# Hybrid layer: causal latent attention, spatial gating, output projection and LayerNorm

A Trainium2 kernel in Tile, and a series of changes to it. Each change is traced through the code, then its result is given.

Phase 1 runs twice over 1024 tokens: it keeps `x` as rounded and residual parts in `xbuf` (`xv`), and produces the gating products, the latent `ckv`, and the rotated queries, which go through DRAM. Phase 2 walks eight heads in blocks of 512 queries: `score` makes transposed scores on the PE, ScalarE takes the exponential, and `ph` and `pl` hold its rounded and residual parts. `pv`, four steps behind, accumulates into `a_ps` and `b_ps`; the softmax denominator is a row of `b_ps` plus, for `qt > 0`, the partition sums of the GpSimd accumulator `acc`. `xbuf` and `ring` are reused by hand, for `xv`, then `vt`, `q1` and keys, then the projection operands `mo`. Every access to these tiles is tracked, so a write waits for reads that the code issues earlier, and a read gets what the code wrote last.

## The inputs

The reference program's inputs, by name, type and shape:

~~~text
x: float32 [1, 2048, 1024]
positions: int32 [1, 2048]
w_in: float32 [1024, 2464]
q_norm_g: float32 [256]
w_uq: float32 [256, 768]
kv_norm_g: float32 [128]
w_ukv: float32 [128, 1024]
sgu_norm_g: float32 [512]
sgu_norm_b: float32 [512]
w_spatial: float32 [8, 128, 128]
b_spatial: float32 [8, 128]
w_out: float32 [1024, 1024]
ln_g: float32 [1024]
ln_b: float32 [1024]
~~~

## The kernel

This version passes the check below. Parts that the changes do not touch are left out, as marked.

~~~python
import math
from contextlib import ExitStack
import concourse.bass as bass
import concourse.tile as tile
from concourse import bass_utils, mybir
from concourse.masks import make_identity
from concourse._compat import with_exitstack
F32 = mybir.dt.float32
F32R = mybir.dt.float32r
BF16 = mybir.dt.bfloat16
I32 = mybir.dt.int32
AF = mybir.ActivationFunctionType
ALU = mybir.AluOpType
AX = mybir.AxisListType
P = 128
S = 2048
D = 1024
KT = D // P
H = 8
NOPE, ROPE, DV = 64, 32, 64
DQK = NOPE + ROPE
QL, KVL = 256, 128
GW = 512
NB = S // P
NT = S // 512
EPS = 1e-5
ALPHA = 2.0 ** 0.25
SCALE = 1.0 / math.sqrt(DQK)
NEG = -1e30
RND = 12582912.0
INV_FREQ = [1.0, 0.5623413324356079, 0.3162277638912201, 0.17782793939113617,
# ... lines 32 to 35 left out
def _inv_two_pi_parts(n):
    from fractions import Fraction
    rest = Fraction(15915494309189533576888376337251436203445964574046, 10 ** 50)
    parts = []
    for _ in range(n):
        e = math.floor(math.log2(float(rest)))
        q = Fraction(2) ** (e - 10)
        k = int(rest / q)
        parts.append(float(k * q))
        rest -= k * q
    return parts
@with_exitstack
def hybrid_layer_kernel(ctx: ExitStack, tc: tile.TileContext, xT, x, pos, w_feat, w_v, w_c,
                        w_uq, w_uk, w_uv, g_c, sgu_g, sgu_b, w_spT, b_sp,
                        w_out, ln_g, ln_b, out):
    nc = tc.nc
    act, dve, pool, pe, sp = nc.scalar, nc.vector, nc.gpsimd, nc.tensor, nc.sync
    PSUM = bass.MemoryType.PSUM
    def block_order(qt):
        diag, n, order = [4 * qt, 4 * qt + 1, 4 * qt + 2], 4 * qt // 3, []
        for i in range(3):
            order += range(i * n, (i + 1) * n if i < 2 else 4 * qt)
            order.append(diag[i])
        return order
    SLAG, VLAG, CLAG = 2, 3, 2
    SKEW = 4
    YSTART = 6
    VLATE, VSTEP = 12, 2
    DEFER = 6
    sb = ctx.enter_context(tc.tile_pool(name="sb", bufs=1))
    dram = ctx.enter_context(tc.tile_pool(name="dram", bufs=1, space=bass.MemoryType.DRAM))
    ps_a = ctx.enter_context(tc.tile_pool(name="ps_a", bufs=4, space=PSUM))
    ps_b = ctx.enter_context(tc.tile_pool(name="ps_b", bufs=2, space=PSUM))
    ps_c = ctx.enter_context(tc.tile_pool(name="ps_c", bufs=2, space=PSUM))
    za_d = dram.tile([4, P, S], F32, name="za_d")
    ob_d = dram.tile([4, P, S], F32, name="ob_d")
    oa_d = dram.tile([4, P, S], F32, name="oa_d")
    qn_d = dram.tile([2, 4, P, S], F32, name="qn_d")
    qr_d = dram.tile([2, 2, P, S], F32, name="qr_d")
    kr_d = dram.tile([2, ROPE, S], F32, name="kr_d")
    l_d = dram.tile([H, NT, 512], F32, name="l_d")
    r_d = dram.tile([H, NT, 512], F32, name="r_d")
    h_d = dram.tile([4, P, D], F32, name="h_d")
    def f(ap):
        return ap.bitcast(F32)
    def sub(eng, out_, a, b):
        eng.tensor_tensor(out=out_, in0=a, in1=b, op=ALU.subtract)
    def bank_a():
        return ps_a.tile([P, 512], F32, name="bank_a")
    def bank_b():
        return ps_b.tile([P, 512], F32, name="bank_b")
    def bank_c():
        return ps_c.tile([P, 512], F32, name="bank_c")
    def newton(y, v, t):
        dve.tensor_tensor(out=t, in0=y, in1=y, op=ALU.mult)
        dve.scalar_tensor_tensor(out=t, in0=t, scalar=-0.5, in1=v, op0=ALU.mult, op1=ALU.mult)
        dve.scalar_tensor_tensor(out=y, in0=t, scalar=1.5, in1=y, op0=ALU.add, op1=ALU.mult)
    def rsqrt(y, v, t):
        yi, ti = y.bitcast(I32), t.bitcast(I32)
        dve.tensor_scalar(out=ti, in0=v.bitcast(I32), scalar1=1, scalar2=None,
                          op0=ALU.logical_shift_right)
        dve.tensor_scalar(out=yi, in0=ti, scalar1=-1.0, scalar2=float(0x5F3759DF),
                          op0=ALU.mult, op1=ALU.add)
        for _ in range(3):
            newton(y, v, t)
    ident = sb.tile([P, P], F32, name="ident")
    ident16 = sb.tile([P, P], BF16, name="ident16")
    mask16 = sb.tile([P, 3, P], BF16, name="mask16")
    zo = sb.tile([P, 192], F32R, name="zo")
    ckv = sb.tile([P, 2, S], F32R, name="ckv")
    cos_t = sb.tile([P, NB, 16], F32, name="cos_t")
    sin_t = sb.tile([P, NB, 16], F32, name="sin_t")
    ring = sb.tile([P, 6 * 2048], F32R, name="ring")
    xbuf = sb.tile([P, 4 * 4096], F32R, name="xbuf")
    def area16(shape, dt, name):
        return sb.tile(shape, dt, name=name, tag="area16")
    def area12(shape, name):
        return sb.tile(shape, F32R, name=name, tag="area12")
    def raw2k(shape):
        return sb.tile(shape, F32, name="raw", tag="raw", bufs=5)
    def consts_early():
        make_identity(nc, ident)
        make_identity(nc, ident16)
        pool.memset(mask16, 0.0)
        pool.memset(mask16[:, 0, :], NEG)
        pool.affine_select(out=mask16[:, 1, :], in_=mask16[:, 1, :], pattern=[[1, P]],
                           compare_op=ALU.is_ge, fill=NEG, base=0, channel_multiplier=-1)
        pool.affine_select(out=mask16[:, 2, :], in_=mask16[:, 2, :], pattern=[[-1, P]],
                           compare_op=ALU.is_ge, fill=NEG, base=0, channel_multiplier=1)
        pool.memset(f(zo[:, 0:64]), 0.0)
        pool.memset(f(zo[:, 64:128]), 1.0)
        pool.memset(f(zo[:, 128:192]), 0.0)
    pools = {}
    att = {"ph": [xbuf[:, 10240 + i * 512:10752 + i * 512] for i in range(4)]}
    def t2_tile(shape, dt, name, bufs):
        return pools["t2"].tile(shape, dt, name=name, tag=name, bufs=bufs)
    def load_kv_w():
        wkv = att["wkv"] = area12([P, 2, 2, 512], "wkv")
        for i, src in enumerate((w_uk, w_uv)):
            raw = raw2k([P, 512])
            sp.dma_start(out=raw, in_=src)
            act.copy(out=wkv[:, i, 0], in_=raw)
            sub(dve, wkv[:, i, 1], raw, f(wkv[:, i, 0]))
    kt = [ring[0:DQK + 1, i * 4096:(i + 1) * 4096].rearrange("p (c s) -> p c s", c=2) for i in range(3)]
    q1 = xbuf[0:DQK + 1, 12288:16384].rearrange("p (c s) -> p c s", c=2)
    zo_ = [zo[:, 0:128], zo[:, 64:192]]
    def qs_(h):
        return q1 if h % 2 else att["q0"][0:DQK + 1]
    def q_alloc():
        att["q0"] = area16([P, 2, S], F32R, "q0")
    vt = xbuf[:, 0:NB * 640].rearrange("p (g b n) -> p b g n", b=NB, g=2)
    vt5 = xbuf[:, 0:NB * 640].rearrange("p (g b c d) -> p b g c d", b=NB, g=2, d=64)
    def kslot(h):
        return kt[h % 3]
    def k_init(i):
        for c in range(2):
            sp.dma_start(out=f(kt[i][NOPE:DQK, c, :]), in_=kr_d[c])
        pool.memset(f(kt[i][DQK:DQK + 1, 0, :]), 1.0)
    def v_init(b):
        pool.memset(f(vt[:, b, :, 128:192]), 1.0)
    def k_unit(pr_, st):
        ss = slice(st * 512, (st + 1) * 512)
        cs = slice(pr_ * P, (pr_ + 1) * P)
        xps = bank_c()
        for i, (w, c) in enumerate(((0, 0), (1, 0), (0, 1))):
            pe.matmul(xps, att["wkv"][:, 0, w, cs], ckv[:, c, ss], start=(i == 0), stop=(i == 2))
        for e in range(2):
            k_ = kslot(2 * pr_ + e)
            rows = slice(64 * e, 64 * e + 64)
            act.copy(out=k_[0:64, 0, ss], in_=xps[rows])
            sub(dve, k_[0:64, 1, ss], xps[rows], f(k_[0:64, 0, ss]))
    def v_unit(g, b):
        bs = slice(b * P, (b + 1) * P)
        cs = slice(g * 256, (g + 1) * 256)
        xps = bank_c()
        for i, (c, w) in enumerate(((0, 0), (0, 1), (1, 0))):
            pe.matmul(xps[:, :256], ckv[:, c, bs], att["wkv"][:, 1, w, cs], start=(i == 0), stop=(i == 2))
        src = xps[:, 0:256].rearrange("p (g e d) -> p g e d", g=2, d=64)
        hi = vt[:, b, :, 64:320].rearrange("p g (e d) -> p g e d", e=2)[:, :, :, 0:64]
        lo = vt5[:, b, :, 0:5:4, :]
        act.copy(out=hi, in_=src)
        sub(dve, lo, src, f(hi))
    def q_load(h, cols=slice(0, S)):
        qn, qr = 64 * (h % 2), 32 * (h % 4)
        for rows, src in ((slice(0, NOPE), qn_d[:, h // 2, qn:qn + 64]), (slice(NOPE, DQK), qr_d[:, h // 4, qr:qr + 32])):
            sp.dma_start(out=f(qs_(h)[rows, :, cols]), in_=src.rearrange("c p s -> p c s")[:, :, cols])
    mx = {}
    def max_chunks(qb):
        end = (qb + 1) * P
        bounds = list(range(0, end, 512))
        if len(bounds) > 1 and end - bounds[-1] < 256:
            bounds[-1] -= 128
        return [(lo, bounds[c + 1] if c + 1 < len(bounds) else max(end, 256)) for c, lo in enumerate(bounds)]
    def max_unit(h, qb, c):
        if h not in mx:
            mx[h] = sb.tile([P, NB, 4], F32, name="mxt", tag="mxt", bufs=2)
# ... lines 192 to 195 left out
        lo, hi = ch[c]
        last = c + 1 == len(ch)
        xps = bank_c()
        pe.matmul(xps[:, :hi - lo], q_[0:DQK, 0, qb * P:end], k_[0:DQK, 0, lo:hi], start=True, stop=not last)
        if last:
            m0 = end - P - lo
            pe.matmul(xps[:, m0:m0 + P], ident16, mask16[:, 2, :], start=False, stop=True)
        dve.tensor_reduce(out=mx[h][:, qb, c:c + 1], in_=xps[:, :min(hi, end) - lo], axis=AX.X, op=ALU.max)
    def m_finish(h, qt=None):
        n = NB if qt is None else 4
        b0 = 0 if qt is None else 4 * qt
        mm_ = sb.tile([P, NB], F32, name="mrow", tag="mrow", bufs=2)
        dve.tensor_reduce(out=mm_[:, 0:n], in_=mx[h][:, b0:b0 + n], axis=AX.X, op=ALU.max)
        xps = bank_c()
        pe.transpose(xps[0:n, 0:P], mm_[:, 0:n], ident)
        ms = sb.tile([NB, P], F32R, name="mst", tag="mst", bufs=2)
        act.mul(out=ms[0:n], in_=xps[0:n, 0:P], mul=-1.0)
        sp.dma_start(out=f(qs_(h)[DQK:DQK + 1, 0, b0 * P:(b0 + n) * P]), in_=f(ms[0:n]))
    def max_units(h, qt):
        u = [(lambda qb=qb, c=c: max_unit(h, qb, c)) for qb in range(4 * qt, 4 * qt + 4)
             for c in range(len(max_chunks(qb)))]
        return u + [lambda: m_finish(h, qt)]
    def prep(h):
        u = [lambda: q_load(h)]
        if h % 2 == 0:
            u += [(lambda st=st: k_unit(h // 2, st)) for st in range(NT)]
        for qt in range(NT):
            u += max_units(h, qt)
        return u
    def v_units(g):
        return [(lambda b=b: v_unit(g, b)) for b in range(NB)]
    pair = {}
    def finish(h, qt, a_ps, b_ps):
        pr_, e = divmod(h, 2)
        own, oth = slice(64 * e, 64 * e + 64), slice(64 - 64 * e, 128 - 64 * e)
        ts = slice(qt * 512, (qt + 1) * 512)
        if e == 0:
            pair[qt] = t2_tile([P, 512], F32, "opair", 4)
        o_ = pair[qt]
        bsb = t2_tile([P, 512], F32, "bsb", 2)
        act.copy(out=o_[own], in_=a_ps[oth])
        act.copy(out=bsb, in_=b_ps)
        sp.dma_start(out=l_d[h, qt:qt + 1, :], in_=bsb[64 - 64 * e:65 - 64 * e, :])
        dve.tensor_tensor(out=o_[own], in0=a_ps[own], in1=o_[own], op=ALU.add)
        pool.tensor_tensor(out=o_[own], in0=o_[own], in1=bsb[own], op=ALU.add)
        return lambda acc: finish2(h, qt, o_, acc)
    def finish2(h, qt, o_, acc):
        pr_, e = divmod(h, 2)
        ts = slice(qt * 512, (qt + 1) * 512)
        lc = sb.tile([P, 2, 4], F32, name="lc", tag="lc", bufs=3)
        sp.dma_start(out=lc[:, 0], in_=l_d[h, qt].rearrange("(p c) -> p c", c=4))
        if acc is not None:
            aps = bank_c()
            ac = acc.rearrange("p (q c) -> p c q", c=4)
            for c in range(4):
                pe.matmul(aps[:, c:c + 1], ac[:, c], f(zo[:, 64:65]), start=True, stop=True)
            dve.tensor_tensor(out=lc[:, 0], in0=lc[:, 0], in1=aps[:, 0:4], op=ALU.add)
        dve.reciprocal(lc[:, 1], lc[:, 0])
# ... lines 254 to 264 left out
    def tick():
        for d in deferred:
            d[0] -= 1
        while deferred and deferred[0][0] <= 0:
            deferred.pop(0)[1]()
    def main_units(h):
        q_, k_ = qs_(h), kslot(h)
        e, g = h % 2, (h % 4) // 2
        units = []
        for qt in range(NT):
            nblk = 4 * qt + 4
            st_ = {}
            def scores(j, o_, c0, w, qt=qt):
                qs = slice(qt * 512 + c0, qt * 512 + c0 + w)
                js = slice(j * P, (j + 1) * P)
                d = j - 4 * qt
                pe.matmul(o_, k_[0:DQK + 1, 0, js], q_[0:DQK + 1, 0, qs], start=True, stop=False)
                pe.matmul(o_, k_[0:DQK, 1, js], q_[0:DQK, 0, qs], start=False, stop=False)
                pe.matmul(o_, k_[0:DQK, 0, js], q_[0:DQK, 1, qs], start=False, stop=(d < 0))
                if d >= 0:
                    m = mask16[:, 1, :] if d < 3 else mask16[:, 0:2, :]
                    pe.matmul(o_[:, 0:P if d < 3 else 2 * P], ident16, m, start=False, stop=True)
            def score(j, qt=qt, st_=st_, scores=scores):
                d = j - 4 * qt
                c0 = P if d == 1 else 0
                sps = bank_a()
                o_ = sps[:, c0:512]
                if d < 2:
                    scores(j, o_, c0, 512 - c0)
                else:
                    scores(j, sps[:, 0:256], 256, 256)
                    scores(j + 1, sps[:, 256:512], 256, 256)
                n_ = att["n"] = att.get("n", -1) + 1
                if n_ < 2:
                    att["ph"].append(t2_tile([P, 512], F32R, f"ph{n_}", 1))
                ph = att["ph"][n_ % 6]
                pl = t2_tile([P, 512], F32R, "pl", 5)
                act.activation(out=o_, in_=o_, func=AF.Exp, scale=SCALE)
                act.copy(out=ph[:, c0:512], in_=o_)
                sub(dve, pl[:, c0:512], o_, f(ph[:, c0:512]))
                st_[j] = (ph, pl)
                if qt > 0:
                    if d < 2:
                        parts = [(slice(c0, 512), ph[:, c0:512])]
                    else:
                        parts = [(slice(256, 512), ph[:, i * 256:i * 256 + 256]) for i in range(2)]
                    for cs, p_ in parts:
                        if 'p0' not in st_:
                            st_['p0'] = ph
                        elif 'acc' not in st_:
                            st_['acc'] = t2_tile([P, 512], F32, "acc", 2)
                            pool.tensor_tensor(out=st_['acc'], in0=f(st_['p0']), in1=f(p_), op=ALU.add)
                        else:
                            pool.tensor_tensor(out=st_['acc'][:, cs], in0=st_['acc'][:, cs], in1=f(p_), op=ALU.add)
            def pv(j, qt=qt, st_=st_):
                d = j - 4 * qt
                if 'a' not in st_:
                    st_['a'], st_['b'] = bank_b(), bank_b()
                    st_['left'] = 4 * qt + 4
                a_ps, b_ps = st_['a'], st_['b']
                ph, pl = st_.pop(j)
                if d < 2:
                    c0 = P if d == 1 else 0
                    parts = [(j, slice(c0, 512), slice(c0, 512))]
                else:
                    parts = [(j + i, slice(256, 512), slice(256 * i, 256 * i + 256)) for i in range(2)]
                for jj, cs, ps in parts:
                    v_ = vt[:, jj, g]
                    first, last = st_['left'] == 4 * qt + 4, st_['left'] == 1
                    st_['left'] -= 1
                    va, vb = (v_[:, 0:128], v_[:, 64:192]) if e == 0 else (v_[:, 192:320], v_[:, 128:256])
                    pe.matmul(a_ps[:, cs], va, ph[:, ps], start=first, stop=last)
                    pe.matmul(b_ps[:, cs], vb, pl[:, ps], start=first, stop=last and qt > 0)
                    if qt == 0:
                        pe.matmul(b_ps[:, cs], zo_[e], ph[:, ps], start=False, stop=last)
                if last:
                    rest = finish(h, qt, a_ps, b_ps)
                    deferred.append([DEFER, lambda: rest(st_.get('acc'))])
            units += [(score, j, pv) for j in block_order(qt)]
        seq = []
        for i in range(len(units) + SKEW):
            def u(i=i):
                tick()
                if i < len(units):
                    units[i][0](units[i][1])
                if i >= SKEW:
                    units[i - SKEW][2](units[i - SKEW][1])
            seq.append(u)
        return seq
    with ExitStack() as ph1:
        c1 = ph1.enter_context(tc.tile_pool(name="c1", bufs=1))
        tp = ph1.enter_context(tc.tile_pool(name="tp", bufs=1))
        wr = ring.rearrange("p (s c k n) -> p s c k n", s=6, c=2, k=KT)
        wr_h, wr_l = wr[:, :, 0], wr[:, :, 1]
        xv = xbuf.rearrange("p (t c k n) -> p t c k n", t=2, c=2, k=KT)
        def tmp(shape, dt=F32, name="tmp"):
            return tp.tile(shape, dt, name=name, tag="tmp2k", bufs=12)
        def small(shape, name, bufs=3):
            return tp.tile(shape, F32, name=name, tag=name, bufs=bufs)
        def load_w(slot, src):
            for q in range(2):
                ks = slice(4 * q, 4 * q + 4)
                raw = raw2k([P, 4, P])
                sp.dma_start(out=raw, in_=src[:, ks, :])
                act.copy(out=wr_h[:, slot, ks, :], in_=raw)
                sub(pool, wr_l[:, slot, ks, :], raw, f(wr_h[:, slot, ks, :]))
        def load_wide(k, src, n, eng):
            raw = raw2k([P, 4, n])
            sp.dma_start(out=raw, in_=src[:, k, :].rearrange("p (s n) -> p s n", n=n))
            act.copy(out=wr_h[:, 0:4, k, :n], in_=raw)
            sub(eng, wr_l[:, 0:4, k, :n], raw, f(wr_h[:, 0:4, k, :n]))
        def load_x(st, k):
            t = st % 2
            raw = raw2k([P, 512])
            sp.dma_start(out=raw, in_=xT[k * P:(k + 1) * P, st * 512:(st + 1) * 512])
            act.copy(out=xv[:, t, 0, k], in_=raw)
            sub(dve, xv[:, t, 1, k], raw, f(xv[:, t, 0, k]))
        gc_bc = c1.tile([P, QL + KVL], F32, name="gc_bc")
        sg_bc = c1.tile([P, GW], F32, name="sg_bc")
        sb_bc = c1.tile([P, GW], F32, name="sb_bc")
        bsp_bc = c1.tile([P, 4, P], F32, name="bsp_bc")
        def bcast(dst, src, n):
            sp.dma_start(out=dst, in_=src.rearrange("(o n) -> o n", o=1).broadcast_to([n, src.shape[0]]))
        def load_consts():
            bcast(sg_bc, sgu_g, P)
            bcast(sb_bc, sgu_b, P)
            for e in range(2):
                sp.dma_start(out=bsp_bc[64 * e:64 * e + 64], in_=b_sp[e:e + 1].broadcast_to([64, 4, P]))
            bcast(gc_bc, g_c, P)
        def load_spatial():
            wsp = area12([P, 2, H, P], "wsp")
            for hh in range(2):
                hs = slice(4 * hh, 4 * hh + 4)
                raw = raw2k([P, 4, P])
                sp.dma_start(out=raw, in_=w_spT[:, hs, :])
                for j in range(4):
                    pool.affine_select(out=raw[:, j, :], in_=raw[:, j, :], pattern=[[1, P]],
                                       compare_op=ALU.is_ge, fill=0.0, base=0, channel_multiplier=-1)
                act.copy(out=wsp[:, 0, hs, :], in_=raw)
                sub(pool, wsp[:, 1, hs, :], raw, f(wsp[:, 0, hs, :]))
            return wsp
        def load_uq():
            uq = area12([P, 2, 2, 768], "uq")
            for k in range(2):
                for c0, n in ((0, 512), (512, 256)):
                    raw = raw2k([P, n])
                    sp.dma_start(out=raw, in_=w_uq[:, k, c0:c0 + n])
                    act.copy(out=uq[:, 0, k, c0:c0 + n], in_=raw)
                    sub(dve, uq[:, 1, k, c0:c0 + n], raw, f(uq[:, 0, k, c0:c0 + n]))
            return uq
        def rope_units():
            pr = tmp([NB, P, 2], name="pr").bitcast(I32)
            sp.dma_start(out=pr, in_=pos.bitcast(I32).rearrange("(b p two) -> b p two", p=P, two=2))
            pf = tmp([NB, P], name="pf")
            dve.tensor_copy(pf, pr[:, :, 0])
            pps = bank_c()
            pe.transpose(pps[:, 0:NB], pf, ident[0:NB, 0:NB])
            blk = [tmp([P, 2, NB, 16], name=f"rope{i}") for i in range(3)]
            ang, a_l = blk[0][:, 0], blk[0][:, 1]
            acc, t = blk[1][:, 0], blk[1][:, 1]
            r, pc = blk[2][:, 0], blk[2][:, 1, 0]
            dve.tensor_copy(pc, pps[:, 0:NB])
            for i in range(16):
                dve.tensor_scalar(out=ang[:, :, i], in0=pc, scalar1=INV_FREQ[i], scalar2=None, op0=ALU.mult)
            a_hr = tmp([P, NB, 16], F32R, name="rope_h")
            dve.tensor_copy(a_hr, ang)
            a_h = f(a_hr)
            sub(dve, a_l, ang, a_h)
            dve.memset(acc, 0.0)
            def near(dst, src, unit):
                dve.tensor_scalar(out=r, in0=src, scalar1=1.0 / unit, scalar2=RND, op0=ALU.mult, op1=ALU.add)
                dve.tensor_scalar(out=r, in0=r, scalar1=RND, scalar2=unit, op0=ALU.subtract, op1=ALU.mult)
                sub(dve, dst, src, r)
            def term(a, part, top):
                dve.tensor_scalar(out=t, in0=a, scalar1=part, scalar2=None, op0=ALU.mult)
                if top > 20:
                    near(t, t, 2048.0)
                if top > -2:
                    near(t, t, 1.0)
                dve.tensor_tensor(out=acc, in0=acc, in1=t, op=ALU.add)
            def last():
                near(t, acc, 1.0)
                dve.tensor_scalar(out=acc, in0=t, scalar1=0.25, scalar2=None, op0=ALU.add)
                near(acc, acc, 1.0)
                act.activation(out=sin_t, in_=t, func=AF.Sin, scale=2.0 * math.pi)
                act.activation(out=cos_t, in_=acc, func=AF.Sin, scale=2.0 * math.pi)
            units = []
            for a, lim in ((a_h, 28), (a_l, 16)):
                for i, part in enumerate(_inv_two_pi_parts(5)):
                    if lim - 11 * i >= -36:
                        units.append(lambda a=a, part=part, top=lim - 11 * i: term(a, part, top))
            units.append(last)
            return units
        def tok_mm(dst, st, j, n, cols, ks=range(KT)):
            js = slice(j * P, (j + 1) * P)
            xh, xl = xv[:, st % 2, 0], xv[:, st % 2, 1]
            for k in ks:
                for i, (a, b) in enumerate(((xh, wr_h), (xh, wr_l), (xl, wr_h))):
                    pe.matmul(dst[:, :n], a[:, k, js], b[:, 0:4, k, 0:cols],
                              start=(k == 0 and i == 0), stop=(k == KT - 1 and i == 2))
        def feat_mm(dst, st, slot):
            xh, xl = xv[:, st % 2, 0], xv[:, st % 2, 1]
            for k in range(KT):
                for i, (a, b) in enumerate(((wr_h, xh), (wr_l, xh), (wr_h, xl))):
                    pe.matmul(dst, a[:, slot, k, :], b[:, k, :],
                              start=(k == 0 and i == 0), stop=(k == KT - 1 and i == 2))
        def sgu_act(mm):
            gv = tmp([P, 512], name="gv")
            act.activation(out=gv, in_=mm, func=AF.Gelu)
            return gv
        def sgu_norm(gv):
            st6 = small([P, 6], "st6")
            dve.bn_stats(out=st6, in_=gv)
            mv = small([P, 2], "mv")
            dve.bn_aggr(out=mv, in_=st6)
            sm = small([P, 3], "sm")
            dve.tensor_scalar(out=sm[:, 0:1], in0=mv[:, 1:2], scalar1=EPS, scalar2=None, op0=ALU.add)
            rsqrt(sm[:, 1:2], sm[:, 0:1], sm[:, 2:3])
            dve.scalar_tensor_tensor(out=gv, in0=gv, scalar=mv[:, 0:1], in1=sg_bc, op0=ALU.subtract, op1=ALU.mult)
            dve.scalar_tensor_tensor(out=gv, in0=gv, scalar=sm[:, 1:2], in1=sb_bc, op0=ALU.mult, op1=ALU.add)
            return gv
        def sgu_split(gv):
            vh = tmp([P, 512], F32R, name="vh")
            vl = tmp([P, 512], F32R, name="vl")
            act.copy(out=vh, in_=gv)
            sub(dve, vl, gv, f(vh))
            return vh, vl
# ... lines 492 to 529 left out
        def c_turn(cn, b, cq):
# ... lines 531 to 540 left out
            krs = tp.tile([32, 2, P], F32R, name="krs", tag="krs", bufs=2)
# ... lines 542 to 544 left out
        def q_out(src_ps, dst):
            qh = tmp([P, 512], F32R, name="qh")
            ql = tmp([P, 512], F32R, name="ql")
            act.copy(out=qh, in_=src_ps)
            sub(dve, ql, src_ps, f(qh))
            for i, qq in enumerate((qh, ql)):
                sp.dma_start(out=dst[i], in_=f(qq))
# ... lines 552 to 569 left out
        def q_nope(cq, uq, pr_, ss):
            mm = bank_a()
            cs = slice(pr_ * P, (pr_ + 1) * P)
            for k in range(2):
                for i, (w, a) in enumerate(((0, 0), (1, 0), (0, 1))):
                    pe.matmul(mm, uq[:, w, k, cs], cq[:, a, k, :],
                              start=(k == 0 and i == 0), stop=(k == 1 and i == 2))
            q_out(mm, qn_d[:, pr_, :, ss])
        def q_units(st, cq, uq):
# ... lines 579 to 581 left out
            def rope_mm(j):
                qr[j] = q_rope_mm(cq, uq, 4 * st + j)
            def rope_turn(g):
                tt = bank_c()
                for j in range(4):
                    pe.transpose(tt[:, j * P:(j + 1) * P], qr[j][:, g * P:(g + 1) * P], ident)
                q_out(tt, qr_d[:, g, :, ss])
            for j in range(4):
                units.append(lambda j=j: rope_mm(j))
                units.append(lambda j=j: q_nope(cq, uq, j, ss))
            for g in range(2):
                units.append(lambda g=g: rope_turn(g))
            return units
        def feat_act(c, mm):
            tt = tmp([P, 512], name="act_t")
            act.activation(out=tt, in_=mm, func=AF.Gelu if 4 <= c < 8 else AF.Silu)
            return tt
        def feat_out(c, st, tt, gate):
            ss = slice(st * 512, (st + 1) * 512)
            if c < 8:
                gg = gate[:, c % 4, (st % 2) * 512:(st % 2 + 1) * 512]
                if c < 4:
                    pool.tensor_tensor(out=gg, in0=gg, in1=tt, op=ALU.mult)
                else:
                    pool.tensor_tensor(out=tt, in0=gg, in1=tt, op=ALU.mult)
                    sp.dma_start(out=ob_d[c % 4, :, ss], in_=tt)
            else:
                sp.dma_start(out=za_d[c - 8, :, ss], in_=tt)
        def feat(c, st, slot, gate=None):
            mm = bank_a()
            feat_mm(mm, st, slot)
            feat_out(c, st, feat_act(c, mm), gate)
        ring_a = [4, 5, 0, 1, 2, 3, 4, 5]
        for hf in range(2):
            if hf == 0:
# ... lines 617 to 619 left out
                for k in range(KT):
                    load_x(0, k)
                    load_wide(k, w_v, P, dve if k < 4 else pool)
                consts_early()
                load_consts()
# ... lines 625 to 629 left out
            if hf == 0:
                first = [bank_a() for _ in range(4)]
                for k in range(KT):
                    for j in range(4):
                        tok_mm(first[j], 0, j, 512, P, ks=[k])
                first = [sgu_act(mm) for mm in first]
            gvs, vs, late = {}, {}, []
            def v_step(t):
                if t < 8:
                    if hf == 0 and t < 4:
                        pass
                    else:
                        mm = bank_a()
                        tok_mm(mm, 2 * hf + t // 4, t % 4, 512, P)
                    gvs[t] = sgu_norm(sgu_act(mm) if hf or t > 3 else first[t])
                if 0 <= t - SLAG < 8:
                    vs[t - SLAG] = sgu_split(gvs.pop(t - SLAG))
                if 0 <= t - VLAG < 8:
                    sgu_mix(*vs.pop(t - VLAG), wsp, gate, slice((t - VLAG) * P, (t - VLAG + 1) * P))
# ... lines 649 to 652 left out
            for c in range(8):
                if c < 7:
                    load_w(ring_a[c + 1], w_feat[c + 1])
                for s2 in range(2):
# ... lines 657 to 659 left out
                    tt = feat_act(c, mm)
                    late.append((c, st, tt))
                    if 2 * c + s2 < VLAG:
                        v_step(8 + 2 * c + s2)
                    if 2 * c + s2 >= VLAG - 1 or s2 == 0:
                        while late:
                            feat_out(*late.pop(0), gate)
                if hf == 0 and c == 2:
                    rope = rope_units()
                for _ in range(2):
# ... lines 670 to 681 left out
            def c_step(t):
                if t < 8:
                    mm = bank_a()
                    tok_mm(mm, 2 * hf + t // 4, t % 4, 416, 104)
                    cns[t] = c_norm(mm, 8 * hf + t)
                if 0 <= t - CLAG < 8:
                    c_turn(cns.pop(t - CLAG), 8 * hf + t - CLAG, cq[:, (t - CLAG) // 4])
                if t == 3 + CLAG:
                    fill.extend(q_units(2 * hf, cq[:, 0], uq))
                if t == 7 + CLAG:
                    fill.extend(q_units(2 * hf + 1, cq[:, 1], uq))
            def run(n):
                for _ in range(n):
                    if fill:
                        fill.pop(0)()
# ... lines 697 to 700 left out
            for i, (c, s2) in enumerate(za):
# ... lines 702 to 706 left out
                run(10)
                if hf == 0 and i in (5, 7):
                    for k in range(KT):
                        load_x(2 + i // 6, k)
                        if i == 5:
                            load_wide(k, w_v, P, pool)
                if hf == 1:
                    if i == CLAG - 1:
                        fill.extend([load_kv_w, q_alloc, lambda: k_init(0), lambda: k_init(1)])
                        fill.extend([(lambda st=st: q_load(0, slice(st * 512, (st + 1) * 512))) for st in range(NT)])
                        fill.extend([(lambda st=st: k_unit(0, st)) for st in range(NT)])
                        for qt in range(4):
                            fill.extend(max_units(0, qt))
                    if i == 5:
                        for b in range(9):
                            v_init(b)
                            fill.insert(4 * b, lambda b=b: v_unit(0, b))
                    if i == 7:
                        run(100)
                        k_init(2)
                        for b in range(9, VLATE):
                            v_init(b)
                            v_unit(0, b)
    def out_alloc():
        att["oa12"] = area12([P, 6, 512], "oa12")
    def wo16_alloc():
        att["wo16"] = area16([P, 2, 2, D], F32R, "wo16")
    def wo(k, c):
        if k in (2, 3):
            return att["wo16"][:, k - 2, c]
        if k in (6, 7):
            return ckv[:, k - 6, c * 1024:(c + 1) * 1024]
        i = {4: 4, 5: 5, 0: 0, 1: 1}[k]
        return ring[:, i * 2048 + c * 1024:i * 2048 + (c + 1) * 1024]
    def load_wo(k):
        for n in range(2):
            ns = slice(n * 512, (n + 1) * 512)
            raw = raw2k([P, 512])
            sp.dma_start(out=raw, in_=w_out[k * P:(k + 1) * P, ns])
            act.copy(out=wo(k, 0)[:, ns], in_=raw)
            sub(dve, wo(k, 1)[:, ns], raw, f(wo(k, 0)[:, ns]))
    def mo(st, k, c):
        i = 2 * k + c
        if st % 2:
            return ring[:, 4096 + i * 512:4608 + i * 512] if i < 8 else xbuf[:, 8192 + i * 512:8704 + i * 512]
        return xbuf[:, i * 512:i * 512 + 512] if i < 10 else att["oa12"][:, i - 10]
    def load_m(st, k):
        raw = raw2k([P, 512])
        src = oa_d if k < 4 else ob_d
        sp.dma_start(out=raw, in_=src[k % 4, :, st * 512:(st + 1) * 512])
        act.copy(out=mo(st, k, 0), in_=raw)
        sub(dve, mo(st, k, 1), raw, f(mo(st, k, 0)))
    KORD = [4, 5, 6, 7, 0, 1, 2, 3]
    ST6 = sb.tile([P, 4, 2, 6], F32, name="ST6")
    def y_mm(y, st, j, ns, ks):
        js = slice(j * P, (j + 1) * P)
        for k in ks:
            for i, (a, w) in enumerate(((0, 0), (0, 1), (1, 0))):
                pe.matmul(y, mo(st, k, a)[:, js], wo(k, w)[:, ns],
                          start=(k == KORD[0] and i == 0), stop=(k == KORD[-1] and i == 2))
    def y_early_units(j, n):
        ns = slice(n * 512, (n + 1) * 512)
        st_ = {}
        def part(i):
            if i == 0:
                st_["y"] = bank_c()
                st_["x"] = raw2k([P, 512])
                sp.dma_start(out=st_["x"], in_=x[j * P:(j + 1) * P, ns])
            y_mm(st_["y"], 0, j, ns, KORD[2 * i:2 * i + 2])
            if i == 3:
                xr = st_["x"]
                dve.scalar_tensor_tensor(out=xr, in0=xr, scalar=ALPHA, in1=st_["y"], op0=ALU.mult, op1=ALU.add)
                dve.bn_stats(out=ST6[:, j, n, :], in_=xr)
                sp.dma_start(out=h_d[j, :, ns], in_=xr)
        return [(lambda i=i: part(i)) for i in range(4)]
    with ExitStack() as ph2:
        pools["t2"] = ph2.enter_context(tc.tile_pool(name="t2", bufs=1))
        for h in range(H):
            mu = main_units(h)
            pre = prep(h + 1) if h + 1 < H else []
            first = 0
            if h == 0:
                for i, b in enumerate(range(VLATE, NB)):
                    pre.insert(VSTEP * i, lambda b=b: (v_init(b), v_unit(0, b)))
            if h == 7:
                pre = [out_alloc, wo16_alloc]
                for k in KORD:
                    pre += [lambda k=k: load_wo(k), lambda k=k: load_m(0, k)]
                for j in range(4):
                    for n in range(2):
                        pre += y_early_units(j, n)
                first = YSTART
            done = 0
            for i, u in enumerate(mu):
                u()
                want = max(0, i + 1 - first) * len(pre) // (len(mu) - first)
                while done < want:
                    pre[done]()
                    done += 1
                if h == H - 1 and i >= len(mu) - SKEW:
                    n_ = i - (len(mu) - SKEW)
                    for k in KORD[n_ * 8 // SKEW:(n_ + 1) * 8 // SKEW]:
                        load_m(1, k)
            if h == H - 1:
                while deferred:
                    tick()
            if h == 3:
                for u in v_units(1):
                    u()
        def half(tag, bufs=1):
            return t2_tile([P, 512], F32, tag, bufs)
        lg_bc = [half("opair", 4) for _ in range(2)]
        lb_bc = [half("rb", 2), half("opair", 4)]
        for dst, src in ((lg_bc, ln_g), (lb_bc, ln_b)):
            for n in range(2):
                sp.dma_start(out=dst[n], in_=src[n * 512:(n + 1) * 512].rearrange("(o n) -> o n", o=1).broadcast_to([P, 512]))
        def x_load(b):
            xr = [half("ph0"), half("ph1")] if b % 2 else [half("acc", 2) for _ in range(2)]
            for n in range(2):
                sp.dma_start(out=xr[n], in_=x[b * P:(b + 1) * P, n * 512:(n + 1) * 512])
            return xr
        def stat(shape, name):
            return sb.tile(shape, F32, name=name, tag=name, bufs=2)
# ... lines 830 to 842 left out
        for st in range(1, NT):
            if st + 1 < NT:
                for k in KORD:
                    load_m(st + 1, k)
            for j in range(4):
                b = st * 4 + j
                xr = x_load(b)
                hh = [half("pl", 5) for _ in range(2)]
                cuts = ((0, 0, 512), (1, 0, 512)) if b < NB - 1 else ((0, 0, 512), (1, 0, 256), (1, 256, 512))
                st6 = stat([P, len(cuts), 6], f"yst{len(cuts)}")
                for i, (n, c0, c1) in enumerate(cuts):
                    y = bank_a()[:, 0:c1 - c0]
                    y_mm(y, st, j, slice(n * 512 + c0, n * 512 + c1), KORD)
                    h_ = hh[n][:, c0:c1]
                    dve.scalar_tensor_tensor(out=h_, in0=xr[n][:, c0:c1], scalar=ALPHA, in1=y,
                                             op0=ALU.mult, op1=ALU.add)
                    dve.bn_stats(out=st6[:, i, :], in_=h_)
                norm(b, hh, st6)
                if j % 2 and st < 3:
                    b_ = 2 * (st - 1) + j // 2
                    hh = [half("pl", 5) for _ in range(2)]
                    for n in range(2):
                        sp.dma_start(out=hh[n], in_=h_d[b_, :, n * 512:(n + 1) * 512])
                    norm(b_, hh, ST6[:, b_])
_OUTS = [((S, D), 'float32')]
# ... lines 868 to 875 left out
    def chunks(w, n):
        return w.reshape(P, KT, -1, n).transpose(2, 0, 1, 3)
# ... lines 878 to 900 left out
def kernel(**inputs):
# ... lines 902 to 908 left out
    for name, a in _arrange(inputs).items():
# ... lines 910 to 913 left out
        args.append(nc.dram_tensor(f"in_{name}_dram", a.shape, _mybir.dt.from_np(a.dtype), kind="ExternalInput").ap())
    for i, (shape, dtype) in enumerate(_OUTS):
        dt = _mybir.dt.from_np(_np.dtype(dtype))
        args.append(nc.dram_tensor(f"out_{i}_dram", shape, dt, kind="ExternalOutput").ap())
    with _tile.TileContext(nc) as tc:
        hybrid_layer_kernel(tc, *args)
    r = _run(nc, [arrays], core_ids=[0])
    got = tuple(r.results[0][f"out_{i}_dram"] for i in range(len(_OUTS)))
    return got[0].reshape(1, S, D)
~~~

## The check

Each version is built for the chip and then run in the instruction-level simulator with its race detector on. The run must end, and the outputs must be finite and agree with the reference within bounds. A version can fail by a data race (a PSUM bank conflict among them), a semaphore race, a deadlock, NaN or inf, wrong values, a read of memory that it has not written, or a refusal by the build. The simulator fills memory that was never written with NaN and refuses most reads of bytes that still belong to an earlier tile. Tile gives a tile its slot at its first write; tiles of one tag take their slots in the order in which the code first writes them, while other ready work may be reordered; a deadlock over slots is found when the kernel is built.

## Change 1, to the kernel above

~~~diff
--- before.py
+++ after.py
@@ -334,13 +334,14 @@
                     st_['left'] -= 1
                     va, vb = (v_[:, 0:128], v_[:, 64:192]) if e == 0 else (v_[:, 192:320], v_[:, 128:256])
                     pe.matmul(a_ps[:, cs], va, ph[:, ps], start=first, stop=last)
-                    pe.matmul(b_ps[:, cs], vb, pl[:, ps], start=first, stop=last and qt > 0)
-                    if qt == 0:
+                    pe.matmul(b_ps[:, cs], vb, pl[:, ps], start=first, stop=last and d < 0)
+                    if d >= 0:
                         pe.matmul(b_ps[:, cs], zo_[e], ph[:, ps], start=False, stop=last)
                 if last:
                     rest = finish(h, qt, a_ps, b_ps)
                     deferred.append([DEFER, lambda: rest(st_.get('acc'))])
-            units += [(score, j, pv) for j in block_order(qt)]
+            order = block_order(qt)
+            units += [(score, j, pv) for j in order]
         seq = []
         for i in range(len(units) + SKEW):
             def u(i=i):
~~~

The change makes `pv` issue the `zo_[e]` row-sum matmul of `ph` into `b_ps` for diagonal blocks of every `qt`, conditions `stop` on `d < 0`, and names the block order. Two things are to be checked: whether the last matmul into each `b_ps` group alone carries `stop=True`, and whether each block's `ph` enters the softmax denominator exactly once across `acc` and `b_ps`.

`block_order(qt)` ends in `diag[2]`, so the last `pv` of every group has `d` = 2 and two parts, and `st_['left']` reaches 1 at the second part. There the `vb` matmul has `stop=last and d < 0`, which is False, and the `zo_[e]` matmul behind it has `stop=last`, which is True. Blocks with `d < 0` come while `last` is False. The closing matmul alone carries the flag.

`score` still guards its pool adds with `if qt > 0:` and no test of `d`. For `qt` = 1 the order is 0, 4, 1, 5, 2, 3, 6, and all seven `ph` tiles, with blocks 4 to 7 among them, go into `acc`. `pv` now also sums blocks 4 to 7 into the ones rows of `b_ps`. `finish` stores such a row in `l_d`; `finish2` loads it into `lc[:, 0]` and adds `aps`, the partition sums of `acc`. Diagonal weights thus count twice in the denominator and once in `a_ps`. Queries 512 to 2047 are divided by too large a sum, and the values are wrong.

Verdict: it gives wrong values.

Result: the version gave wrong values.

~~~text
output 0 (1, 2048, 1024): relative error 1.361e-01 (under 2e-2 is asked for); farthest at (0, 886, 728): -0.027009882032871246 for 4.047828674316406
~~~

## Change 2, to the kernel above

~~~diff
--- before.py
+++ after.py
@@ -51,16 +51,26 @@
     nc = tc.nc
     act, dve, pool, pe, sp = nc.scalar, nc.vector, nc.gpsimd, nc.tensor, nc.sync
     PSUM = bass.MemoryType.PSUM
+    def pooled(j, qt):
+        return qt > 0 and j - 4 * qt < DP
     def block_order(qt):
-        diag, n, order = [4 * qt, 4 * qt + 1, 4 * qt + 2], 4 * qt // 3, []
-        for i in range(3):
-            order += range(i * n, (i + 1) * n if i < 2 else 4 * qt)
-            order.append(diag[i])
-        return order
+        diag, off = [4 * qt, 4 * qt + 1, 4 * qt + 2], list(range(4 * qt))
+        if not MERGE:
+            diag += [4 * qt + 3]
+        if SPREAD == 2 and off:
+            return off[0:1] + diag + off[1:]
+        if not SPREAD or not off:
+            return off + diag
+        n, out_ = len(off) // len(diag), []
+        for i in range(len(diag)):
+            out_ += off[i * n:(i + 1) * n] if i < len(diag) - 1 else off[i * n:]
+            out_.append(diag[i])
+        return out_
     SLAG, VLAG, CLAG = 2, 3, 2
     SKEW = 4
     YSTART = 6
-    VLATE, VSTEP = 12, 2
+    SPREAD, MERGE = 1, 1
+    DP = 3
     DEFER = 6
     sb = ctx.enter_context(tc.tile_pool(name="sb", bufs=1))
     dram = ctx.enter_context(tc.tile_pool(name="dram", bufs=1, space=bass.MemoryType.DRAM))
@@ -286,10 +296,10 @@
                     pe.matmul(o_[:, 0:P if d < 3 else 2 * P], ident16, m, start=False, stop=True)
             def score(j, qt=qt, st_=st_, scores=scores):
                 d = j - 4 * qt
-                c0 = P if d == 1 else 0
+                c0 = max(0, P * min(d, 2)) if d < 2 or not MERGE else 0
                 sps = bank_a()
                 o_ = sps[:, c0:512]
-                if d < 2:
+                if d < 2 or not MERGE:
                     scores(j, o_, c0, 512 - c0)
                 else:
                     scores(j, sps[:, 0:256], 256, 256)
@@ -303,7 +313,7 @@
                 act.copy(out=ph[:, c0:512], in_=o_)
                 sub(dve, pl[:, c0:512], o_, f(ph[:, c0:512]))
                 st_[j] = (ph, pl)
-                if qt > 0:
+                if pooled(j, qt):
                     if d < 2:
                         parts = [(slice(c0, 512), ph[:, c0:512])]
                     else:
@@ -323,8 +333,8 @@
                     st_['left'] = 4 * qt + 4
                 a_ps, b_ps = st_['a'], st_['b']
                 ph, pl = st_.pop(j)
-                if d < 2:
-                    c0 = P if d == 1 else 0
+                if d < 2 or not MERGE:
+                    c0 = max(0, P * min(d, 2))
                     parts = [(j, slice(c0, 512), slice(c0, 512))]
                 else:
                     parts = [(j + i, slice(256, 512), slice(256 * i, 256 * i + 256)) for i in range(2)]
@@ -334,13 +344,14 @@
                     st_['left'] -= 1
                     va, vb = (v_[:, 0:128], v_[:, 64:192]) if e == 0 else (v_[:, 192:320], v_[:, 128:256])
                     pe.matmul(a_ps[:, cs], va, ph[:, ps], start=first, stop=last)
-                    pe.matmul(b_ps[:, cs], vb, pl[:, ps], start=first, stop=last and qt > 0)
-                    if qt == 0:
+                    pe.matmul(b_ps[:, cs], vb, pl[:, ps], start=first, stop=last and pooled(j, qt))
+                    if not pooled(j, qt):
                         pe.matmul(b_ps[:, cs], zo_[e], ph[:, ps], start=False, stop=last)
                 if last:
                     rest = finish(h, qt, a_ps, b_ps)
                     deferred.append([DEFER, lambda: rest(st_.get('acc'))])
-            units += [(score, j, pv) for j in block_order(qt)]
+            order = block_order(qt)
+            units += [(score, j, pv) for j in order]
         seq = []
         for i in range(len(units) + SKEW):
             def u(i=i):
@@ -724,7 +735,7 @@
                     if i == 7:
                         run(100)
                         k_init(2)
-                        for b in range(9, VLATE):
+                        for b in range(9, NB):
                             v_init(b)
                             v_unit(0, b)
     def out_alloc():
@@ -785,9 +796,6 @@
             mu = main_units(h)
             pre = prep(h + 1) if h + 1 < H else []
             first = 0
-            if h == 0:
-                for i, b in enumerate(range(VLATE, NB)):
-                    pre.insert(VSTEP * i, lambda b=b: (v_init(b), v_unit(0, b)))
             if h == 7:
                 pre = [out_alloc, wo16_alloc]
                 for k in KORD:
~~~

The change parameterises block order, diagonal merging and row-sum pooling through `SPREAD`, `MERGE`, `DP` and `pooled`, and runs all remaining `v_init` and `v_unit(0, b)` calls before attention. Two things are to be checked: whether `vt` blocks 12 to 15 are written only after the last reads of the `xv` data sharing `xbuf`, and whether each `ph` is summed exactly once, in `acc` or `b_ps`.

`vt` block `b` takes `xbuf` columns 320`b` and 5120 + 320`b` onward, so blocks 12 to 15 cover 3840 to 5119 and 8960 to 10239, in both halves of `xv`. They are now written under `if i == 7:` of the second half, the eighth of four `za_d` slices times two `s2`. In the first half the same loop, by that step, has let `load_x(2, k)` and `load_x(3, k)` overwrite all of `xv[:, 0]` and `xv[:, 1]`, so its `xv` reads are issued by then. The tracked dependencies hold each V write behind them. The queued `k_unit(0, 3)` reads the same `ckv` columns, 1536 to 2047.

With `MERGE` = 1, `j - 4 * qt` is at most 2, below `DP` = 3, so `pooled(j, qt)` equals `qt > 0`. `score` adds to `acc` when it is true; `pv` issues `zo_[e]` when it is false. Each `ph` is summed once. `c0` is 0 for `d` below 1 and 128 for `d` = 1, and the order for `qt` = 1 is 0, 4, 1, 5, 2, 3, 6. Numerator and denominator cover the same blocks.

Verdict: it passes the check.

Result: the version passed the check.

## Change 3, to the kernel above

~~~diff
--- before.py
+++ after.py
@@ -724,7 +724,7 @@
                     if i == 7:
                         run(100)
                         k_init(2)
-                        for b in range(9, VLATE):
+                        for b in range(9, NB):
                             v_init(b)
                             v_unit(0, b)
     def out_alloc():
@@ -747,8 +747,8 @@
             sub(dve, wo(k, 1)[:, ns], raw, f(wo(k, 0)[:, ns]))
     def mo(st, k, c):
         i = 2 * k + c
-        if st % 2:
-            return ring[:, 4096 + i * 512:4608 + i * 512] if i < 8 else xbuf[:, 8192 + i * 512:8704 + i * 512]
+        if st == 2:
+            return xbuf[:, 5120 + i * 512:5632 + i * 512]
         return xbuf[:, i * 512:i * 512 + 512] if i < 10 else att["oa12"][:, i - 10]
     def load_m(st, k):
         raw = raw2k([P, 512])
~~~

The change extends the early V loop to `NB`, keeps the head-0 insertions, and makes `mo` use `xbuf` from column 5120 for `st == 2` and the former even-`st` buffers otherwise. Two things are to be checked: whether `xbuf[:, 5120:13312]` has no pending reader when `load_m(2, k)` writes it, and whether every `y_early_units` read of `mo(0, k, c)` precedes the `load_m(1, k)` write there.

`load_m(2, k)` is issued in the final loop at `st` = 1 and fills `xbuf` columns 5120 to 13311: the second V group, the four `ph` slots from 10240 and part of `q1` from 12288. Besides the residual subtraction in `v_unit`, which is also issued ahead of that loop, their readers sit in `main_units` and, for `q1`, also in the `max_unit` calls of `pre`, issued inside `for h in range(H):`, ahead of that loop, and the write waits for them all. `mo(1, k, c)` lies in columns 0 to 5119 and `oa12`. This place holds.

Head 7 has 36 + 4 = 40 steps, and `pre` has 2 + 16 + 32 = 50 units. With `first` = 6, `want` is 45, 47, 48 and 50 at steps 36 to 39. Step 36 ends with `load_m(1, 4)` and `load_m(1, 5)`, which now overwrite `mo(0, 4, c)` and `mo(0, 5, c)`. Unit 46, counted from 0, is part 0 of `j` = 3, `n` = 1; it multiplies these two at step 37. Parts 1 and 2 follow the loads of 6, 7 and of 0, 1 in the same way. Rows 384 to 511, columns 512 to 1023, take six of eight products from other tokens, so the values are wrong.

Verdict: it gives wrong values.

Result: the version gave wrong values.

~~~text
output 0 (1, 2048, 1024): relative error 1.870e-01 (under 2e-2 is asked for); farthest at (0, 423, 798): -8.406343460083008 for 5.5964531898498535
~~~

## Change 4, to the kernel above

~~~diff
--- before.py
+++ after.py
@@ -785,9 +785,6 @@
             mu = main_units(h)
             pre = prep(h + 1) if h + 1 < H else []
             first = 0
-            if h == 0:
-                for i, b in enumerate(range(VLATE, NB)):
-                    pre.insert(VSTEP * i, lambda b=b: (v_init(b), v_unit(0, b)))
             if h == 7:
                 pre = [out_alloc, wo16_alloc]
                 for k in KORD:
~~~

The change removes the head-0 insertion of `v_init(b)` and `v_unit(0, b)` for `b` from `VLATE` to `NB - 1` into `pre`. Two things are to be checked: whether every `vt` block that `pv` reads for heads 0 to 3 holds its V values by then, and whether columns 128:192 of every `vt` block are set to 1.0 before any head reads them.

The early loops run `v_unit(0, b)` for `b` 0 to 8 and for `range(9, VLATE)`, which is 9 to 11. Blocks 12 to 15 of `vt` are `xbuf` columns 3840 to 5119 and 8960 to 10239. Those columns still hold `xv`: parts of `x` that `load_x(2, k)` and `load_x(3, k)` wrote. `block_order(3)` contains 12, 13 and 14, the last merged with 15, so for `qt` = 3 `pv` of heads 0 to 3 multiplies `ph` and `pl` by token features where V belongs. For head 0, `va` of block 12 is `xbuf[:, 3840:3968]`. The bytes were written, so nothing is refused and nothing is NaN; the weighted sums for queries 1536 to 2047 are simply wrong.

Columns 128:192 of a block are set by `v_init(b)`, which now reaches only `b` 0 to 11. `v_units(1)` after head 3 rewrites columns 0:128 and 192:320 of every block and leaves 128:192 alone. Heads 4 to 7 therefore weight the `pl` row sums of blocks 12 to 15 by old `x` as well, a smaller second fault.

Verdict: it gives wrong values.

Result: the version gave wrong values.

~~~text
output 0 (1, 2048, 1024): relative error 8.841e-02 (under 2e-2 is asked for); farthest at (0, 1846, 521): -2.681490659713745 for -7.867338180541992
~~~

## Change 5, on top of change 2

~~~diff
--- before.py
+++ after.py
@@ -811,10 +811,6 @@
                 while done < want:
                     pre[done]()
                     done += 1
-                if h == H - 1 and i >= len(mu) - SKEW:
-                    n_ = i - (len(mu) - SKEW)
-                    for k in KORD[n_ * 8 // SKEW:(n_ + 1) * 8 // SKEW]:
-                        load_m(1, k)
             if h == H - 1:
                 while deferred:
                     tick()
~~~

The change removes the `load_m(1, k)` calls from the last `SKEW` steps of head 7 and leaves the final loop's `load_m(st + 1, k)` calls as they are. Two things are to be checked: whether `load_m(2, k)` writes only buffers whose `mo(0, k, c)` readers precede it, and whether `mo(1, k, c)` holds the `st == 1` operands when `y_mm` reads it.

`load_m(2, k)` is issued at `st` = 1 of the final loop. For even `st`, `mo` returns `xbuf` columns 0 to 5119 and `oa12`, the buffers of `mo(0, k, c)`. Besides the residual subtraction in `load_m(0, k)`, which is also in `pre`, the readers of `mo(0, k, c)` are the 32 parts of `y_early_units` in `pre`; `want` reaches `len(pre)` = 50 at step 39 of head 7, so all are issued before the final loop, and the tracked write waits for them. This place holds.

For odd `st`, `mo` returns `ring` columns 4096 to 8191 for `k` 0 to 3 and `xbuf` columns 12288 to 16383 for `k` 4 to 7. The calls left in the printed code are `load_m(0, k)` in `pre` and `load_m(st + 1, k)`, whose guard admits `st` 1 and 2, hence 2 and 3. `y_mm(y, st, j, ...)` at `st` = 1 therefore reads what attention left there: `kt[1]`, the keys of head 7 since 7 % 3 = 1, and `q1`, the queries of head 7, with older data in the rows above 96. Output rows 512 to 1023 project keys and queries in place of the layer's features, so finite but wrong values come out.

Verdict: it gives wrong values.

Result: the version gave wrong values.

~~~text
output 0 (1, 2048, 1024): relative error 7.062e-01 (under 2e-2 is asked for); farthest at (0, 831, 375): -8.001912117004395 for 13.561088562011719
~~~
